# A change to a kernel

A Trainium2 kernel in raw Bass. Each change is traced through the code before it is run; then its result is given, and at the end why.

## The inputs

From the reference program:

~~~python
D_MODEL = 1024
BATCH = 1
SEQ = 256
DEPTH = 2
HEAD_DIM = 64
ROPE_THETA = 10000.0
Q_BLOCK = 128
MLA_HEADS = 4
MLA_NOPE = 64
MLA_ROPE = 32
MLA_V = 64
MLA_Q_LORA = 256
MLA_KV_LORA = 128
MOBA_HEADS = 6
MOBA_BLOCK = 256
MOBA_TOPK = 3
MOBA_Q_CHUNK = 32
DIL_HEADS = 6
DIL_PAIRS = ((128, 1), (512, 4), (2048, 16))
MLA_W = MLA_HEADS * MLA_V
MOBA_W = MOBA_HEADS * HEAD_DIM
DIL_W = DIL_HEADS * HEAD_DIM
MIX_W = MLA_W + MOBA_W + DIL_W
SPLITS = (MLA_Q_LORA, MLA_KV_LORA, MLA_ROPE, 3 * MOBA_W, 3 * DIL_W)
N_IN = sum(SPLITS)
N_EXPERTS = 64
N_GROUPS = 8
EXP_PER_GROUP = N_EXPERTS // N_GROUPS
TOP_K = 2
D_EXPERT = 256
MOE_BLOCK = 128
ALPHA = (2 * DEPTH) ** 0.25
BETA = (8 * DEPTH) ** -0.25
LN_EPS = 1e-5
RMS_EPS = 1e-6
kernel_name = "hymba_mla_moba_dilated_grouped_moe"
_drawn_inputs = setup_inputs
def setup_inputs(seed: int = 0) -> dict:
    key = jax.random.key(seed)
    ks = jax.random.split(key, 17)
    def nrm(k, shape, scale):
        return jax.random.normal(k, shape, jnp.float32) * scale
    x = nrm(ks[0], (BATCH, SEQ, D_MODEL), 1.0)
    col = jnp.concatenate([
        jnp.ones((MLA_Q_LORA + MLA_KV_LORA + MLA_ROPE + 2 * MOBA_W,), jnp.float32),
        jnp.full((MOBA_W,), BETA, jnp.float32),
        jnp.ones((2 * DIL_W,), jnp.float32),
        jnp.full((DIL_W,), BETA, jnp.float32)])
    w_in = nrm(ks[1], (DEPTH, D_MODEL, N_IN), D_MODEL ** -0.5) * col
    mla_q_norm = 1.0 + nrm(ks[2], (DEPTH, MLA_Q_LORA), 0.02)
    mla_w_uq = nrm(ks[3], (DEPTH, MLA_Q_LORA, MLA_HEADS * (MLA_NOPE + MLA_ROPE)), MLA_Q_LORA ** -0.5)
    mla_kv_norm = 1.0 + nrm(ks[4], (DEPTH, MLA_KV_LORA), 0.02)
    kv_col = jnp.tile(jnp.concatenate([jnp.ones((MLA_NOPE,), jnp.float32), jnp.full((MLA_V,), BETA, jnp.float32)]), MLA_HEADS)
    mla_w_ukv = nrm(ks[5], (DEPTH, MLA_KV_LORA, MLA_HEADS * (MLA_NOPE + MLA_V)), MLA_KV_LORA ** -0.5) * kv_col
    w_out = nrm(ks[6], (DEPTH, MIX_W, D_MODEL), MIX_W ** -0.5 * BETA)
    ln1_g = 1.0 + nrm(ks[7], (DEPTH, D_MODEL), 0.02)
    ln1_b = nrm(ks[8], (DEPTH, D_MODEL), 0.02)
    router_w = nrm(ks[9], (D_MODEL, N_EXPERTS), D_MODEL ** -0.5)
    router_b = nrm(ks[10], (N_EXPERTS,), 0.01)
    moe_w1 = nrm(ks[11], (DEPTH, N_EXPERTS, D_MODEL, D_EXPERT), D_MODEL ** -0.5)
    moe_w3 = nrm(ks[12], (DEPTH, N_EXPERTS, D_MODEL, D_EXPERT), D_MODEL ** -0.5)
    moe_w2 = nrm(ks[13], (DEPTH, N_EXPERTS, D_EXPERT, D_MODEL), D_EXPERT ** -0.5 * BETA)
    ln2_g = 1.0 + nrm(ks[14], (DEPTH, D_MODEL), 0.02)
    ln2_b = nrm(ks[15], (DEPTH, D_MODEL), 0.02)
    return {"x": x, "w_in": w_in, "mla_q_norm": mla_q_norm, "mla_w_uq": mla_w_uq,
            "mla_kv_norm": mla_kv_norm, "mla_w_ukv": mla_w_ukv, "w_out": w_out,
            "ln1_g": ln1_g, "ln1_b": ln1_b, "router_w": router_w, "router_b": router_b,
            "moe_w1": moe_w1, "moe_w3": moe_w3, "moe_w2": moe_w2,
            "ln2_g": ln2_g, "ln2_b": ln2_b}
def setup_inputs(seed=0):
    import zlib
    import numpy as np
    out = dict(_drawn_inputs(seed))
    spreads = {}
    factors = {'mla_q_norm': 8.0, 'mla_kv_norm': 8.0}
    for name, (base, spread) in spreads.items():
        noise = np.random.default_rng([zlib.crc32(name.encode()), seed]).standard_normal(out[name].shape)
        drawn = base * np.exp(spread * noise) if base else spread * noise
        out[name] = __import__('jax').numpy.asarray(drawn.astype(out[name].dtype))
    for name, factor in factors.items():
        out[name] = (out[name] * factor).astype(out[name].dtype)
    return out
~~~

## The kernel

This version passes the check below. Parts that the changes do not touch are left out, as marked.

~~~python
import numpy as np
DEPTH, SEQ, DM = 2, 256, 1024
P = 128
NT = SEQ // P
ROPE_THETA = 10000.0
MLA_HEADS, NOPE, ROPE, VDIM = 4, 64, 32, 64
Q_LORA, KV_LORA = 256, 128
HEADS, HD = 6, 64
GW = HEADS * HD
N_IN = Q_LORA + KV_LORA + ROPE + 6 * GW
QK = NOPE + ROPE
DC = DM // P
NE, NG, EPG, FE, TOP_K = 64, 8, 8, 256, 2
BLK = 32
NB = P // BLK
# ... lines 16 to 23 left out
W13, W2 = 2 * DC * FE, 2 * DM
# ... lines 25 to 55 left out
def program(nc, a, consts, const_at, out):
# ... lines 57 to 70 left out
    with ctx:
# ... lines 72 to 74 left out
        x = sb("x", NT * DM)[:, :].rearrange("p (t d) -> p t d", t=NT)
        small = sb("small", 416)
        iters = sb("iters", 1, I32)
        w13_even = sb("w13_even", NB * W13)
        w2_even = sb("w2_even", NB * W2)
        w13_mem = sb("w13_odd", NB * W13)
        w2_mem = sb("w2_odd", NB * W2)
        moe_mem = sb("moe", 4096)
        def w13_views(mem):
            return [mem[:, k * W13:(k + 1) * W13].rearrange("p (m c f) -> p m c f", m=2, c=DC) for k in range(NB)]
        def w2_views(mem):
            return [mem[:, k * W2:(k + 1) * W2].rearrange("p (c d) -> p c d", c=2) for k in range(NB)]
        w13_slots = [w13_views(w13_even), w13_views(w13_mem)]
        w2_slots = [w2_views(w2_even), w2_views(w2_mem)]
# ... lines 89 to 92 left out
            v = at[0][:, at[1]:at[1] + n]
            at[1] += n
            assert at[1] <= at[0].shape[1], at
            return v
        def w_block(n):
            return part(DC * n).rearrange("p (c n) -> p c n", c=DC)
        within(w13_even)
        w_blk = [w_block(n) for o, n in IN_COLS[:5]]
        within(w2_even)
        w_blk += [w_block(n) for o, n in IN_COLS[5:]]
        within(w13_mem)
        shared = part(2 * W13)
        w_out_half = [shared[:, (1 - h) * W13:(2 - h) * W13].rearrange("p (c n) -> p c n", c=DC) for h in range(2)]
        QUARTER = DC // 2 * GW
        t_sum = [[shared[:, (2 * (p % 2) + i) * QUARTER:(2 * (p % 2) + i + 1) * QUARTER].rearrange("p (c n) -> p c n", n=GW)
                  for i in range(2)] for p in range(3)]
        vg = [part(NT * GW).rearrange("p (t n) -> p t n", t=NT) for g in range(2)]
        q1, k1 = [part(3 * SEQ).rearrange("p (i t) -> p i t", i=3) for i in range(2)]
        def s_part():
            return part(DC // 2 * P).rearrange("p (c t) -> p c t", t=P)
        s1, s4 = s_part(), s_part()
        assert at[1] <= 3 * W13
        at[1] = 3 * W13
        qaT, kaT, q0, k0 = [part(3 * SEQ).rearrange("p (i t) -> p i t", i=3) for i in range(4)]
# ... lines 117 to 123 stand in the diff
        nrm = moe_mem[:, 2 * DM:3 * DM], moe_mem[:, DM:2 * DM]
        c0 = part(NT * C0).rearrange("p (t n) -> p t n", t=NT)
        w_uq = part(2 * MLA_HEADS * QK).rearrange("p (c n) -> p c n", c=2)
        w_ukv = part(MLA_HEADS * (NOPE + VDIM))
        ckvT = part(SEQ)
        rot = part(GW)
        roped = [part(GW) for i in range(2)]
        s2 = s_part()
        assert at[1] <= 3 * W2
        at[1] = 3 * W2
        cqT = part(2 * SEQ).rearrange("p (c t) -> p c t", c=2)
        qan, kan = [part(NT * MLA_HEADS * QK).rearrange("p (t n) -> p t n", t=NT) for i in range(2)]
        ln1_gb = w2_mem[:, 3 * W2:3 * W2 + 2 * DM].rearrange("p (v d) -> p v d", v=2)
        within(moe_mem)
        partial = part(NB * 2 * FE).rearrange("p (k n) -> p k n", k=NB)
        xg = part(DC * P).rearrange("p (c s) -> p c s", c=DC)
        chosen = part(NT * P).rearrange("p (t s) -> p t s", t=NT)
        gated = part(NT * P).rearrange("p (t s) -> p t s", t=NT)
        scatter = part(NT * P)
        gate, pos = [part(NT * NE).rearrange("p (t e) -> p t e", t=NT) for i in range(2)]
        eg, hn = partial[:, 0, 0:FE], partial[:, 0, FE:2 * FE]
        hT = partial[:, 1, 0:2 * P].rearrange("p (c s) -> p c s", c=2)
        y_rows = moe_mem[:, 2 * 2 * FE:2 * 2 * FE + DM]
        within(moe_mem)
# ... lines 148 to 158 left out
        assert at[1] <= DM
# ... lines 160 to 180 left out
        bank = [ctx.enter_context(nc.psum_tensor(f"bank{i}", [P, 512], F)) for i in range(8)]
        q_bank, r_bank, t_bank = [[bank[i] for i in of] for of in ((2, 1, 0), (3, 0, 1), (0, 2, 0))]
# ... lines 183 to 203 left out
        x_ready = Signal("x_ready", 4)
        xT_psum, xT_dve, xT_act = Signal("xT_psum", 8), Signal("xT_dve", 3), Signal("xT_act", 7)
        h_psum, h_act = Signal("h_psum", 2), Signal("h_act", 2)
        x_sums, w_sums, prod, copied, comb = (
# ... lines 208 to 218 left out
        mix_psum = Signal("mix_psum", 4)
# ... lines 220 to 222 left out
        z_ready, n_ready, y_set, y_seeded = (
            Signal("z_ready", 4), Signal("n_ready", 2), Signal("y_bits_set", 4), Signal("y_seeded", 4))
# ... lines 225 to 240 left out
        dve_step, dve_batch_step = Signal("dve_step"), Signal("dve_batch_step")
        def after(eng, l, sig, n):
            eng.wait_ge(sig.sem, l * sig.per_layer + (n + sig.start))
# ... lines 244 to 252 left out
        ln_gb = ln1_gb, ln2_gb
# ... lines 254 to 259 left out
        def _(sp):
# ... lines 261 to 263 left out
            for l in range(DEPTH):
# ... lines 265 to 267 left out
                        sp.dma_start(w_blk[b][:, 4 * h:4 * h + 4, :], w_in[l, :, h, :, o:o + n]
                                     ).then_inc((half_in if b == 0 and h == 0 else block_in[b]).sem, 16)
                def load_w_out(h):
                    sp.dma_start(w_out_half[h], w_out[l, :, :, h * 512:(h + 1) * 512]).then_inc(w_out_in[h].sem, 16)
                def load_w13(e, k, parity):
                    for m, w in enumerate((w1, w3)):
                        sp.dma_start(w13_slots[parity][k][:, m, :, :].rearrange("p c f -> p (c f)"),
                                     w[l * NE + e * NB + k]).then_inc(w13_in[parity][k].sem, 16)
                def load_w2(e, k, parity):
                    sp.dma_start(w2_slots[parity][k].rearrange("p c d -> p (c d)"),
                                 w2[l * NE + e * NB + k]).then_inc(w2_in[parity][k].sem, 16)
                b0 = batches_before(sp, base)
                sp.wait_ge(part_psum.sem, b0 * NB + (part_psum.start - NB))
                load_block(0)
                if l == 0:
                    sp.dma_start(x[:, 1, :], x_in[:, 1, :]).then_inc(x_loaded[1].sem, 16)
                load_block(1)
                load_block(2)
                sp.wait_ge(y2_psum.sem, b0 + y2_psum.start)
                sp.dma_start(w_uq, a["mla_w_uq"].rearrange("l (c p) n -> l p c n", p=P)[l]).then_inc(mla_w_in.sem, 16)
                sp.dma_start(w_ukv, a["mla_w_ukv"][l]).then_inc(mla_w_in.sem, 16)
                sp.dma_start(g_q, a["mla_q_norm"].rearrange("l (c p) -> l p c", p=P)[l],
                             allow_slow_non_contiguous=True).then_inc(mla_w_in.sem, 16)
                sp.dma_start(g_kv, a["mla_kv_norm"].rearrange("l (c p) -> l p c", p=P)[l],
# ... lines 292 to 299 stand in the diff
                for v, name in enumerate(("ln1_g", "ln1_b")):
                    sp.dma_start(g_cols[:, v, :], a[name].rearrange("l (p c) -> l p c", c=DC)[l]).then_inc(cols_in.sem, 16)
                    sp.dma_start(r_cols[:, v, :].rearrange("p (h c) -> p h c", h=2),
                                 a[name].rearrange("l (h p c) -> l p h c", h=2, c=4)[l]).then_inc(cols_in.sem, 16)
                    sp.dma_start(n2_cols[:, v, :].rearrange("p (h c) -> p h c", h=2),
                                 a[("ln2_g", "ln2_b")[v]].rearrange("l (h p c) -> l p h c", h=2, c=4)[l]
                                 ).then_inc(cols_in.sem, 16)
                after(sp, l, comb, 4)
                load_w13(0, 0, 0)
                load_w13(0, 1, 0)
                after(sp, l, upT_psum, 4)
                load_ln(sp, l, 0)
                after(sp, l, comb, 8)
                load_w13(0, 2, 0)
                load_w13(0, 3, 0)
                load_w_out(0)
                after(sp, l, s_psum, 10)
                load_w13(1, 3, 1)
                after(sp, l, ropT_psum, 8)
                load_w2(1, 2, 1)
                after(sp, l, prod, 20)
                load_w_out(1)
                after(sp, l, comb, 11)
                for k in range(3):
# ... lines 324 to 329 stand in the diff
                load_w13(1, 0, 1)
                load_w2(1, 1, 1)
                after(sp, l, z_psum, 2)
                load_w2(1, 0, 1)
                m, b0 = start_batches(sp, base, l)
                def load_first(j, back, e, parity):
                    for k in range(NB):
                        sp.wait_ge(part_psum.sem, (b0 + j) * NB + (part_psum.start + k + 1 - back))
                        plain(sp)
                        load_w13(e, k, parity)
                def load_batch(j, back, e, parity):
                    load_first(j, back, e, parity)
                    sp.wait_ge(y2_psum.sem, (b0 + j) + (y2_psum.start + 1 - back // NB))
                    plain(sp)
                load_first(2, 2 * NB, 2, 0)
                after(sp, l, x0_ready, 2)
                after(sp, l, x1_ready, 2)
                load_w2(1, 3, 1)
                sp.wait_ge(y2_psum.sem, b0 + (2 + y2_psum.start + 1 - 2))
                plain(sp)
                for k in range(NB):
                    load_w2(2, k, 0)
                load_batch(3, 2 * NB, 3, 1)
                for k in range(NB):
                    load_w2(3, k, 1)
                with sp.Fori(4, m, 2) as j_even:
                    for parity in range(2):
                        j = j_even + parity
                        load_batch(j, 2 * NB, j & (BATCHES - 1), parity)
                        for k in range(NB):
                            load_w2(j & (BATCHES - 1), k, parity)
                load_batch(m, 2 * NB, BATCHES - 2, 0)
                for k in range(NB):
                    load_w2(BATCHES - 2, k, 0)
                load_batch(m, NB, BATCHES - 1, 1)
                for h in range(2):
                    for k in range(NB):
                        e = l * NE + ((BATCHES - 1) * NB + k)
                        sp.dma_start(w2_slots[1][k][:, :, h * 512:(h + 1) * 512],
                                     w2[e].rearrange("p (c d) -> p c d", c=2)[:, :, h * 512:(h + 1) * 512]
                                     ).then_inc((w2_in[1][k] if h else w2_first_in).sem, 16)
                sp.wait_ge(part_psum.sem, (b0 + m) * NB + (part_psum.start + 2 * NB - 1))
                load_ln(sp, l, 1)
                sp.reg_add(base, base, m + 2)
            for t, h, sig, n in ((1, 0, out_dve, 1), (1, 1, out_dve, 2), (0, 1, out_pool, 1), (0, 0, out_dve, 3)):
                sp.wait_ge(sig.sem, n)
                cols = slice(h * 512, (h + 1) * 512)
                sp.dma_start(x_out[:, t, cols], x[:, t, cols]).then_inc(stored.sem, 16)
            sp.wait_ge(stored.sem, 4 * 16)
        @block.gpsimd
        def _(pool):
            nc.gpsimd.memset(small[:, 0:8], 1.0).then_inc(small_set.sem, 1)
            pool.wait_ge(block_in[0].sem, 16)
            pool.dma_start(CT[:, P:], consts[:, P:]).then_inc(consts_in.sem, 16)
            pool.wait_ge(consts_in.sem, 16)
            for l in range(DEPTH):
                def powers(i, lo, n):
                    after(pool, l, pow_in, i + 1)
                    nc.gpsimd.tensor_tensor(rstd[:, lo:lo + n], ms[:, lo:lo + n], const("minus_half", 0, n),
                                            ALU.pow).then_inc(pow_out.sem, 1)
# ... lines 390 to 395 stand in the diff
                    steps[0] += 1
                    ins.then_inc(pool_step.sem, 1)
                    after(pool, l, pool_step, steps[0])
                def by_column(v, h):
                    return r_cols[:, v, 4 * h:4 * h + 4].unsqueeze(2).broadcast_to([P, 4, NE])
                def total(first, out):
                    plink(first)
                    a0 = fold_mem[0]
                    plink(pt(a0[:, 0:2, :], a0[:, 0:2, :], a0[:, 2:4, :], ALU.add))
                    return pt(out, a0[:, 0, :], a0[:, 1, :], ALU.add)
                for h in range(2):
                    last = pt(fold_mem[h], router[:, 4 * h:4 * h + 4, :], by_column(1, h), ALU.mult)
                plink(last)
                plink(total(pt(fold_mem[0], fold_mem[0], fold_mem[1], ALU.add), fold_mem[1][:, 0, :]))
                for h in range(2):
                    last = pt(router[:, 4 * h:4 * h + 4, :], router[:, 4 * h:4 * h + 4, :], by_column(0, h), ALU.mult)
                plink(last)
                total(pt(fold_mem[0], router[:, 0:4, :], router[:, 4:8, :], ALU.add), fold_mem[0][:, 0, :]).then_inc(sums_ok.sem, 1)
                powers(1, 4, 1)
                powers(2, 5, 1)
                after(pool, l, xT_psum, 8)
                after(pool, l, n_ready, 2)
                after(pool, l, ln_in[0], 32)
                after(pool, l, routed, 1)
# ... lines 420 to 432 left out
            pt(x[:, 0, quarter], x[:, 0, quarter], ln2_gb[:, 0, quarter], ALU.mult).then_inc(pool_step.sem, 1)
            pool.wait_ge(pool_step.sem, DEPTH * POOL_STEPS + 1)
            pt(x[:, 0, quarter], x[:, 0, quarter], ln2_gb[:, 1, quarter], ALU.add).then_inc(out_pool.sem, 1)
        @block.tensor
        def _(pe):
# ... lines 438 to 450 left out
            for l in range(DEPTH):
# ... lines 452 to 485 left out
                def product(to, rows, weights, fresh):
# ... lines 487 to 489 left out
                    last.then_inc(prod.sem, 1)
                def quarter_rows(t, half):
                    return xT[:, half, t * P:(t + 1) * P]
                def product_1(p):
                    after(pe, l, block_in[2 * p + 1], 32)
                    if p == 2:
                        after(pe, l, comb, 8)
                    product(q_bank[p], quarter_rows(0, lower), w_blk[2 * p + 1][:, lower, :], True)
                def product_2(p):
                    if p == 1:
                        after(pe, l, comb, 3)
                    elif p == 2:
                        after(pe, l, copied, 6)
                    product(r_bank[p], quarter_rows(0, upper), w_blk[2 * p + 1][:, upper, :], True)
# ... lines 504 to 508 left out
                def product_5(p):
                    after(pe, l, comb, 4 * p + 1)
                    product(r_bank[p], s1, t_sum[p][0], True)
# ... lines 512 to 523 left out
                def product_3(p):
                    after(pe, l, comb, 4 * p + 2)
                    after(pe, l, x_sums, 4)
                    product(r_bank[p], s4, w_blk[2 * p + 2][:, upper, :], False)
# ... lines 528 to 535 left out
                def latent_scores():
                    after(pe, l, comb, 7)
# ... lines 538 to 550 left out
                def score_pair(i):
                    after(pe, l, s_masked, 2 * i)
                    g, j = divmod(i - MLA_HEADS // 2, 3)
                    q, k = [[of[g][64 * z:64 * z + 64, j, :] for z in range(2)] for of in (qT, kT)]
# ... lines 555 to 559 left out
                def turn_pair(i):
                    for z in range(2):
                        n = 2 * i + z
                        after(pe, l, p_done, n + 1)
                        if i:
                            after(pe, l, pT_sb, n - 1)
                        for j in range(3):
                            last = nc.tensor.transpose(pT_bank[z][:, j * P:(j + 1) * P],
                                                       probs[n % PROBS][:, j * P:(j + 1) * P], ident)
                        last.then_inc(pT_psum.sem, 1)
# ... lines 570 to 574 left out
                def value_pair(i):
                    after(pe, l, pT_sb, 2 * i + 2)
                    if i:
                        after(pe, l, o_sb, i)
                    for z in range(2):
                        mm(o_bank[64 * z:64 * z + 64, 0:SEQ], value(2 * i + z, 0), probsT[z][:, 0:SEQ],
                           start=True, stop=False)
                    for z in range(2):
                        last = mm(o_bank[64 * z:64 * z + 64, P:SEQ], value(2 * i + z, 1), probsT[z][:, SEQ:SK],
                                  start=False, stop=True)
                    last.then_inc(o_psum.sem, 1)
                def out_chunk(t, h, c):
                    if c == 0:
                        after(pe, l, *((comb, 11) if t == 0 else (s_masked, 2 * PAIRS)))
                    if t == 0:
                        if c == 0:
                            after(pe, l, w_out_in[h], 16)
                        after(pe, l, o_sb, c + 1)
                    last = mm(mix_bank[t][h][:, :], oT[:, c, t * P:(t + 1) * P], w_out_half[h][:, c, :],
                              start=c == 0, stop=c == DC - 1, skip_group_check=True)
                    if c == DC - 1:
                        last.then_inc(mix_psum.sem, 1)
# ... lines 597 to 647 left out
                turn_up(kan, 1)
                product_5(1)
                product_7(1)
                product_4(1)
                product_3(1)
                latent_scores()
                product_1(2)
                product_2(2)
                after(pe, l, ropT_sb, 4)
                turn_pair(0)
                score_pair(2)
                after(pe, l, s_masked, 4)
                turn(4)
                value_pair(0)
                product_6(2)
                product_5(2)
                turn_pair(1)
                score_pair(3)
                turn(5)
                value_pair(1)
                product_7(2)
                turn_pair(2)
                score_pair(4)
                turn(6)
# ... lines 672 to 680 stand in the diff
                after(pe, l, sums_ok, 1)
# ... lines 682 to 692 stand in the diff
                out_chunk(0, 0, 4)
                for c in range(3):
                    out_chunk(0, 1, c)
                turn_pair(6)
                out_chunk(0, 1, 3)
                out_chunk(0, 0, 5)
                value_pair(6)
                turn_pair(7)
                out_chunk(0, 1, 4)
                out_chunk(0, 1, 5)
                value_pair(7)
                out_chunk(0, 0, 6)
                out_chunk(0, 1, 6)
                out_chunk(0, 0, 7)
                out_chunk(0, 1, 7)
                def route(t, h):
                    after(pe, l, xT_act, 3 + 2 * t + h + 1)
                    if t == 1 and h == 0:
                        after(pe, l, z_lin, 1)
                    for c in range(4 * h, 4 * h + 4):
                        last = mm(bank[0][:, t * NE:(t + 1) * NE], xT[:, c, t * P:(t + 1) * P], router[:, c, :],
                                  start=c == 0, stop=c == DC - 1)
                    if h == 1:
                        last.then_inc(z_psum.sem, 1)
# ... lines 717 to 719 left out
                for c in range(4):
                    out_chunk(1, 0, c)
                transpose_z(0, 0)
                transpose_z(0, 1)
                for c in range(4, 7):
                    out_chunk(1, 0, c)
# ... lines 726 to 729 left out
                out_chunk(1, 0, 7)
                for c in range(5):
                    out_chunk(1, 1, c)
# ... lines 733 to 739 left out
                out_chunk(1, 1, 5)
                out_chunk(1, 1, 6)
                out_chunk(1, 1, 7)
# ... lines 743 to 864 left out
        def _(v):
# ... lines 866 to 875 left out
            for l in range(DEPTH):
# ... lines 877 to 893 left out
                def finish_rows(t):
                    after(v, l, xT_psum, 2 * t + 2)
                    after(v, l - 1, ln_in[1], 32)
                    for v_, op in ((0, ALU.mult), (1, ALU.add)):
                        for h in range(2):
                            cols = slice(h * 512, (h + 1) * 512)
                            last = tt(x[:, t, cols], x[:, t, cols], ln2_gb[:, v_, cols], op)
                            if v_ == 1:
                                last.then_inc(x_ready.sem, 1)
                        if v_ == 0:
                            link(last)
# ... lines 905 to 916 left out
                def combine(n, p, need, copies, to, one, other):
                    after(v, l, prod, 7 * p + need)
                    after(v, l, copied, 3 * p + copies)
                    signal(tt(to, one, other[:, 0:GW], ALU.add), comb, 4 * p + n)
                def spare(p, i):
                    return w_blk[2 * p + 1][:, i, :]
# ... lines 923 to 926 left out
                def rope_home(i):
                    if i >= 2:
                        after(v, l, ropT_psum, i - 1)
                    return roped[i % 2]
# ... lines 931 to 933 left out
                def weight_sum(p, n):
                    b00, b10 = [w_blk[2 * p + 1][:, half, :] for half in (lower, upper)]
                    b01, b11 = [w_blk[2 * p + 2][:, half, :] for half in (lower, upper)]
                    if n == 1:
                        after(v, l, block_in[2 * p + 1], 32)
                        after(v, l, block_in[2 * p + 2], 32)
                        ins = tt(t_sum[p][0], b01, b00, ALU.subtract)
                    elif n == 2:
                        ins = tt(t_sum[p][1], b11, t_sum[p][0], ALU.subtract)
                    elif n == 3:
                        ins = tt(b01, b11, b01, ALU.subtract)
                    else:
                        after(v, l, prod, 7 * p + 2)
                        ins = tt(b10, b10, t_sum[p][1], ALU.subtract)
                    signal(ins, w_sums, 4 * p + n)
                copy_xT(0)
                copy_xT(1)
                if l == 0:
                    nc.vector.memset(red[:, :], 0.0).then_inc(x_ready.sem, 4)
                    after(v, l, x_ready, 4)
                def squares(t):
                    after(v, l, h_act, t + 1)
                    for i, (o, n) in enumerate(((0, Q_LORA), (Q_LORA, KV_LORA))):
                        link(nc.vector.tensor_tensor_reduce(
                            out=rot[:, 0:n], in0=c0[:, t, o:o + n], in1=c0[:, t, o:o + n], scale=1.0, scalar=0.0,
                            op0=ALU.mult, op1=ALU.add, accum_out=sumsq[:, 2 * i + t:2 * i + t + 1]))
                after(v, l, xT_dve, 3)
                after(v, l, xT_act, 3)
                signal(tt(s1, quarter_rows(1, lower), quarter_rows(1, upper), ALU.add), x_sums, 1)
                signal(tt(s2, s1, quarter_rows(0, lower), ALU.subtract), x_sums, 2)
                signal(tt(s3, quarter_rows(0, lower), quarter_rows(1, lower), ALU.subtract), x_sums, 3)
                signal(tt(s4, quarter_rows(0, upper), s2, ALU.subtract), x_sums, 4)
                squares(0)
                weight_sum(0, 1)
                weight_sum(0, 2)
# ... lines 969 to 981 stand in the diff
                for t in range(NT):
                    link(rope(halves(kr[:, t, :], 1, ROPE // 2), halves(c0[:, t, Q_LORA + KV_LORA:C0], 1, ROPE // 2),
# ... lines 984 to 995 stand in the diff
                turn_rope(3, 0)
                for t in range(NT):
                    after(v, l, up_act, t + 1)
                    q_r = turned(qan, t).rearrange("p h (z d) -> p h z d", z=2)
                    signal(rope(q_r, q_r, halves(rot[:, 0:MLA_HEADS * ROPE], MLA_HEADS, ROPE // 2),
                                *tables(ROPE, t, MLA_HEADS)), up_dve, t + 1)
                def mask(n):
                    scale = (QK if n < MLA_HEADS else HD) ** -0.5
                    mask = "dilated" if n >= MLA_HEADS + HEADS else "causal"
                    after(v, l, s_psum, n + 1)
                    if n >= PROBS:
                        after(v, l, pT_psum, n - PROBS + 1)
                    for t, (lo, hi) in enumerate(((0, P), (P, SK))):
                        last = nc.vector.tensor_tensor_reduce(
                            out=probs[n % PROBS][:, lo:hi], in0=score_bank[n if n < MLA_HEADS else n % 2][:, lo:hi],
                            in1=const(mask, P if t == 0 else 0, SEQ),
                            scale=-scale, scalar=3e38, op0=ALU.add, op1=ALU.min,
                            accum_out=neg_max[:, 2 * n + t:2 * n + t + 1])
                    last.then_inc(s_masked.sem, 1)
                def scale_probs(n):
                    after(v, l, e_done, n + 1)
                    link(nc.vector.reciprocal(inv_sum[:, 2 * n:2 * n + 2], row_sum[:, 2 * n:2 * n + 2]))
                    for t, (lo, hi) in enumerate(((0, P), (P, SK))):
                        last = ts(probs[n % PROBS][:, lo:hi], probs[n % PROBS][:, lo:hi],
                                  inv_sum[:, 2 * n + t:2 * n + t + 1], None, ALU.mult)
                    last.then_inc(p_done.sem, 1)
# ... lines 1022 to 1036 stand in the diff
                mask(2)
                mask(3)
                scale_probs(0)
                scale_probs(1)
                combine(1, 2, 2, 1, spare(2, 3), spare(2, 0), r_bank[2])
                mask(4)
                mask(5)
                scale_probs(2)
                scale_probs(3)
                turn_rope(5, 0)
                weight_sum(2, 4)
                mask(6)
                mask(7)
                scale_probs(4)
                scale_probs(5)
                rope_home(6)
                turn_rope(6, 0, spare(2, 3))
                combine(2, 2, 4, 3, vg[1][:, 1, :], spare(2, 2), r_bank[2])
                mask(8)
                mask(9)
                scale_probs(6)
                scale_probs(7)
                after(v, l, prod, 20)
                rope_home(7)
                turn_rope(7, 1, q_bank[2][:, 0:GW])
                scale_probs(8)
                scale_probs(9)
                combine(3, 2, 7, 2, vg[1][:, 0, :], spare(2, 1), r_bank[2])
                mask(10)
                mask(11)
                scale_probs(10)
                scale_probs(11)
                for n in range(12, 16, 2):
                    mask(n)
# ... lines 1071 to 1076 stand in the diff
                nc.vector.tensor_copy(logit_bias, bank[7][:, NE:2 * NE]).then_inc(logit_bias_ok.sem, 1)
                def add_mix(t, h):
                    cols = slice(h * 512, (h + 1) * 512)
                    after(v, l, mix_psum, 2 * t + h + 1)
                    signal(stt(out=x[:, t, cols], in0=x[:, t, cols], scalar=float(ALPHA), in1=mix_bank[t][h][:, :],
                               op0=ALU.mult, op1=ALU.add), z_ready, 2 * t + h + 1)
                    return nc.vector.bn_stats(stats[:, t, h, :], x[:, t, cols])
                def moments(t, o, eps):
                    link(nc.vector.bn_aggr(mean_var[:, t, :], stats[:, t, 0:2, :].rearrange("p i s -> p (i s)")))
                    ts(ms[:, o:o + 1], mean_var[:, t, 1:2], eps, None, ALU.add).then_inc(pow_in.sem, 1)
                def center(turn, t, source, halves=(0, 1)):
                    after(v, l, ln_in[turn], 32)
                    for h in halves:
                        cols = slice(h * 512, (h + 1) * 512)
                        last = stt(out=x[:, t, cols], in0=source(h), scalar=mean_var[:, t, 0:1],
                                   in1=ln_gb[turn][:, 0, cols], op0=ALU.subtract, op1=ALU.mult)
                    link(last)
                def stretch(turn, t, ready, halves=(0, 1)):
                    o = 4 + 2 * turn + t
                    after(v, l, pow_out, 2 + 2 * turn + t)
                    for h in halves:
                        cols = slice(h * 512, (h + 1) * 512)
                        stt(out=x[:, t, cols], in0=x[:, t, cols], scalar=rstd[:, o:o + 1], in1=ln_gb[turn][:, 1, cols],
                            op0=ALU.mult, op1=ALU.add).then_inc(ready.sem, 1)
                def center_first(h):
                    after(v, l, xT_psum, 6)
                    after(v, l, n_ready, 1)
                    center(0, 0, lambda h: x[:, 0, h * 512:(h + 1) * 512], (h,))
                def scores(t):
                    after(v, l, pow_out, 2 + t)
                    link(ts(shift[:, t:t + 1], mean_var[:, t, 0:1], rstd[:, 4 + t:5 + t], -1.0, ALU.mult, ALU.mult))
# ... lines 1108 to 1138 left out
                def place(t):
                    after(v, l, rank_psum, t + 1)
                    link(stt(out=pos[:, t, :], in0=bank[1][:, t * NE:(t + 1) * NE], scalar=1.0, in1=key[:, t, :],
                             op0=ALU.add, op1=ALU.mult))
                    return choose_tile(0, t)
                def choose(e, b):
                    for t in range(NT):
                        last = choose_tile(e, t)
                    last.then_inc(chosen_ok.sem, 1)
                    v.wait_ge(chosen_ok.sem, b + 1)
                def weigh(e, b):
                    g = gate[:, :, bass.ds(e * NB, NB)].unsqueeze(3).broadcast_to([P, NT, NB, BLK])
                    for t in range(NT):
                        tt(gated[:, t, :].rearrange("p (k s) -> p k s", k=NB),
                           chosen[:, t, :].rearrange("p (k s) -> p k s", k=NB), g[:, t, :, :], ALU.mult)
                    here = pos[:, :, bass.ds(e * NB, NB)]
                    ts(here, here, -float(BLK), None, ALU.add).then_inc(gated_ok.sem, 1)
                    v.wait_ge(gated_ok.sem, b + 1)
                def copy_gathered(g):
                    v.wait_ge(gathered[0].sem, g + 1)
                    nc.vector.tensor_copy(xg[:, 0:4, :], bank[2][:, :].rearrange("p (c s) -> p c s", c=4)
                                          ).then_inc(xg_dve.sem, 1)
                for h in range(2):
                    link(add_mix(0, h))
# ... lines 1163 to 1168 stand in the diff
                link(add_mix(1, 0))
                signal(place(0), chosen_first, 1)
                weigh_scores(0)
                weights(0)
                center_first(0)
                link(add_mix(1, 1))
                moments(1, 5, LN_EPS)
                center_first(1)
                scores(1)
                select(1)
                stretch(0, 0, x0_ready, (0,))
                b0 = batches_before(v, base)
                place(1).then_inc(chosen_ok.sem, 1)
                v.wait_ge(chosen_ok.sem, b0 + 1)
                after(v, l, rank_psum, 3)
                link(nc.vector.tensor_reduce(red[:, 0:1], bank[0][:, 2 * NE:3 * NE], X, ALU.max))
                link(ts(v1[:, 0, 0:MAX_ROUNDS - 1], const("thresholds"), red[:, 0:1], None, ALU.is_lt))
                link(nc.vector.tensor_reduce(red[:, 1:2], v1[:, 0, 0:MAX_ROUNDS - 1], X, ALU.add))
                signal(ts(iters[:, :], red[:, 1:2], float(BATCHES), float(BATCHES - 2), ALU.mult, ALU.add), routed, 1)
                weigh_scores(1)
                stretch(0, 0, x0_ready, (1,))
                after(v, l, cols_in, 96)
                v.wait_ge(gathered[0].sem, b0 + 1)
                for c in range(4):
# ... lines 1193 to 1261 left out
        def _(act):
# ... lines 1263 to 1270 left out
            for l in range(DEPTH):
# ... lines 1272 to 1294 left out
                def take_roped(i, dst, t):
                    after(act, l, ropT_psum, i + 1)
                    copy(dst[:, :, t * P:(t + 1) * P],
                         turn_bank[i][:, 0:GW].rearrange("p (i t) -> p i t", i=3)).then_inc(ropT_sb.sem, 1)
                def copy_bank(p, n):
                    after(act, l, prod, 7 * p + 2 * n - 1)
# ... lines 1301 to 1303 left out
                def exps(n):
                    after(act, l, s_masked, n + 1)
                    for t, (lo, hi) in enumerate(((0, P), (P, SK))):
                        c = 2 * n + t
                        last = fn(probs[n % PROBS][:, lo:hi], probs[n % PROBS][:, lo:hi], ACT.Exp,
                                  bias=neg_max[:, c:c + 1], scale=-1.0, accum_out=row_sum[:, c:c + 1])
                    last.then_inc(e_done.sem, 1)
# ... lines 1311 to 1333 left out
                copy_bank(0, 3)
                take_roped(0, qT[0], 0)
                for t in range(NT):
                    after(act, l, up_psum, t + 1)
                    copy(qan[:, t, :], bank[6 + t][:, 0:MLA_HEADS * QK]
                         ).then_inc(up_act.sem, 1)
                take_roped(1, kT[0], 1)
                for t in range(NT):
                    after(act, l, up_psum, 2 + t + 1)
                    up = bank[6 + t][:, :].rearrange("p (h d) -> p h d", h=MLA_HEADS)
                    copy(kan[:, t, 0:PLAIN].rearrange("p (h d) -> p h d", h=MLA_HEADS), up[:, :, 0:NOPE])
                    copy(va[:, t, :, :], up[:, :, NOPE:NOPE + VDIM]).then_inc(up_act.sem, 1)
                copy_bank(1, 1)
                for i, dst in enumerate((qaT, kaT)):
                    take_roped(2 + i, (qT, kT)[i][0], 1 - i)
                    if i == 1:
                        copy_bank(1, 2)
                    for t in range(NT):
                        after(act, l, upT_psum, 2 * i + t + 1)
                        copy(dst[:, :, t * P:(t + 1) * P],
                             bank[6 + t][:, 0:GW].rearrange("p (i t) -> p i t", i=3)).then_inc(upT_sb.sem, 1)
                copy_bank(1, 3)
                exps(0)
                exps(1)
# ... lines 1358 to 1364 stand in the diff
                    take_turned(i)
                    take_roped(4 + i, (qT, kT)[i // 2][1], (1, 0, 0)[i])
                    exps(4 + 2 * i)
# ... lines 1368 to 1379 stand in the diff
                        exps(2 * i + 5)
                def route(t):
                    copy_xT(t, 1, 4 + 2 * t + 2)
                    after(act, l, z_lin, t + 1)
                    fn(ez[:, t, :], ez[:, t, :], ACT.Exp, scale=-1.0).then_inc(z_exp.sem, 1)
                    fn(nrm[t], x[:, t, :], ACT.Identity, scale=rstd[:, 4 + t:5 + t], bias=shift[:, t:t + 1]
                       ).then_inc(n_ready.sem, 1)
                def seed(t):
                    for h in range(2):
                        after(act, l, y_set, 2 * t + h + 1)
                        after(act, l, (x0_ready, x1_ready)[t], h + 1)
                        copy(Y[t][h][:, :], x[:, t, h * 512:(h + 1) * 512]).then_inc(y_seeded.sem, 1)
                copy_xT(0, 0, 5)
                route(0)
                copy_xT(1, 0, 7)
                route(1)
                m, b0 = start_batches(act, base, l)
                seed(0)
                def copy_gathered(g):
                    act.wait_ge(gathered[1].sem, g + 1)
                    copy(xg[:, 4:8, :], bank[3][:, :].rearrange("p (c s) -> p c s", c=4)).then_inc(xg_act.sem, 1)
                after(act, l, cols_in, 96)
                act.wait_ge(gathered[1].sem, b0 + 1)
                for c in range(4):
# ... lines 1404 to 1427 left out
def kernel(**inputs):
# ... lines 1429 to 1437 left out
    shape = (1, SEQ, DM)
# ... lines 1439 to 1442 left out
~~~

## The check

Each version is built for the chip and then run in the instruction-level simulator with its race detector on. The run must end, and the outputs must be finite and agree with the reference within bounds. A version can fail by a data race, a semaphore race, a deadlock, NaN or inf, wrong values, a read of memory that it has not written, or a refusal by the build. The simulator fills memory that was never written with NaN and refuses most reads of bytes that still belong to an earlier tile.

## Change 1, to the kernel above

~~~diff
--- before.py
+++ after.py
@@ -117,7 +117,7 @@
         qT, kT = (q0, q1), (k0, k1)
         va = part(NT * MLA_HEADS * VDIM).rearrange("p (t h d) -> p t h d", t=NT, h=MLA_HEADS)
         s3 = s_part()
-        ln2_gb = w13_mem[:, 2 * W13:2 * W13 + 2 * DM].rearrange("p (v d) -> p v d", v=2)
+        ln2_gb = w2_even[:, 3 * W2:3 * W2 + 2 * DM].rearrange("p (v d) -> p v d", v=2)
         within(w2_mem)
         xT = part(DC * SEQ).rearrange("p (c t) -> p c t", c=DC)
         oT = w2_mem[:, W2:2 * W2].rearrange("p (c t) -> p c t", c=DC)
@@ -292,8 +292,7 @@
                              allow_slow_non_contiguous=True).then_inc(mla_w_in.sem, 16)
                 for b in range(3, 7):
                     load_block(b)
-                load_w2(0, 3, 0)
-                after(sp, l, x_ready, 4)
+                after(sp, l, prod, 1)
                 sp.dma_start(router.rearrange("p (h c) e -> p h (c e)", h=2),
                              a["router_w"].rearrange("(h p c) e -> p h (c e)", h=2, c=4)).then_inc(router_in.sem, 16)
                 sp.dma_start(router_bias, a["router_b"].partition_broadcast(P)).then_inc(router_in.sem, 16)
@@ -324,6 +323,8 @@
                     load_w2(0, k, 0)
                 after(sp, l, o_psum, PAIRS)
                 load_w13(1, 2, 1)
+                after(sp, l, x_ready, 4)
+                load_w2(0, 3, 0)
                 after(sp, l, mix_psum, 3)
                 load_w13(1, 1, 1)
                 after(sp, l, mix_psum, 4)
@@ -390,6 +391,7 @@
                 powers(0, 0, 4)
                 after(pool, l, router_in, 32)
                 after(pool, l, cols_in, 96)
+                after(pool, l, comb, 8)
                 pt = nc.gpsimd.tensor_tensor
                 steps = [0]
                 def plink(ins):
@@ -672,9 +674,10 @@
                 value_pair(2)
                 product_4(2)
                 turn_pair(3)
-                value_pair(3)
                 product_3(2)
                 turn(7)
+                value_pair(3)
+                turn_pair(4)
                 after(pe, l, ropT_sb, 8)
                 score_pair(5)
                 pe.wait_ge(consts_in.sem, 16)
@@ -682,11 +685,12 @@
                 for v in range(2):
                     last = mm(bank[7][:, v * NE:(v + 1) * NE], const("ones"), fold_mem[v][:, 0, :], start=True, stop=True)
                 last.then_inc(sums_psum.sem, 1)
-                turn_pair(4)
+                out_chunk(0, 0, 0)
+                out_chunk(0, 0, 1)
+                value_pair(4)
                 score_pair(6)
-                value_pair(4)
-                for c in range(4):
-                    out_chunk(0, 0, c)
+                out_chunk(0, 0, 2)
+                out_chunk(0, 0, 3)
                 turn_pair(5)
                 score_pair(7)
                 value_pair(5)
@@ -969,13 +973,13 @@
                 squares(1)
                 ts(ms[:, 0:2], sumsq[:, 0:2], 1.0 / Q_LORA, RMS_EPS, ALU.mult, ALU.add)
                 ts(ms[:, 2:4], sumsq[:, 2:4], 1.0 / KV_LORA, RMS_EPS, ALU.mult, ALU.add).then_inc(pow_in.sem, 1)
+                combine(1, 0, 2, 1, rope_home(0), spare(0, 0), r_bank[0])
                 weight_sum(0, 3)
                 after(v, l, pow_out, 1)
                 for t in range(NT):
                     for i, (o, n) in enumerate(((0, Q_LORA), (Q_LORA, KV_LORA))):
                         last = ts(c0[:, t, o:o + n], c0[:, t, o:o + n], rstd[:, 2 * i + t:2 * i + t + 1], None, ALU.mult)
                 last.then_inc(c_norm.sem, 1)
-                combine(1, 0, 2, 1, rope_home(0), spare(0, 0), r_bank[0])
                 weight_sum(0, 4)
                 v.wait_ge(consts_in.sem, 16)
                 turn_rope(0, 0)
@@ -984,12 +988,8 @@
                               halves(rot[:, 0:ROPE], 1, ROPE // 2), *tables(ROPE, t, 1)))
                     nc.vector.tensor_copy(turned(kan, t),
                                           kr[:, t, :].unsqueeze(1).broadcast_to([P, MLA_HEADS, ROPE]))
-                if l:
-                    finish_rows(0)
                 combine(2, 0, 4, 3, rope_home(1), spare(0, 2), r_bank[0])
                 turn_rope(1, 1)
-                if l:
-                    finish_rows(1)
                 combine(3, 0, 6, 3, rope_home(2), spare(0, 2), t_bank[0])
                 turn_rope(2, 1)
                 combine(4, 0, 7, 2, rope_home(3), spare(0, 1), r_bank[0])
@@ -1022,15 +1022,14 @@
                 weight_sum(1, 1)
                 weight_sum(1, 2)
                 weight_sum(1, 3)
-                after(v, l, x_ready, 4)
                 combine(1, 1, 2, 1, vg[0][:, 0, :], spare(1, 0), r_bank[1])
                 weight_sum(1, 4)
                 weight_sum(2, 1)
+                weight_sum(2, 2)
+                weight_sum(2, 3)
                 combine(2, 1, 4, 3, rope_home(4), spare(1, 2), r_bank[1])
                 turn_rope(4, 1)
-                weight_sum(2, 2)
                 combine(3, 1, 6, 3, vg[0][:, 1, :], spare(1, 2), t_bank[1])
-                weight_sum(2, 3)
                 combine(4, 1, 7, 2, rope_home(5), spare(1, 1), r_bank[1])
                 mask(0)
                 mask(1)
@@ -1071,6 +1070,8 @@
                     mask(n + 1)
                     scale_probs(n)
                     scale_probs(n + 1)
+                if l:
+                    finish_rows(0)
                 after(v, l, sums_psum, 1)
                 stt(out=router, in0=bank[7][:, 0:NE].unsqueeze(1).broadcast_to([P, DC, NE]), scalar=-1.0 / DM, in1=router,
                     op0=ALU.mult, op1=ALU.add).then_inc(router_ok.sem, 1)
@@ -1163,6 +1164,8 @@
                 moments(0, 4, LN_EPS)
                 link(nc.vector.memset(find_one, BIG))
                 link(nc.vector.memset(find_mem, BIG))
+                if l:
+                    finish_rows(1)
                 after(v, l, router_in, 32)
                 scores(0)
                 select(0)
@@ -1358,7 +1361,6 @@
                 exps(2)
                 exps(3)
                 copy_bank(2, 1)
-                after(act, l, x_ready, 4)
                 for i in range(3):
                     if i:
                         copy_bank(2, i + 1)
@@ -1368,12 +1370,13 @@
                     take_output(i)
                     exps(5 + 2 * i)
                 take_turned(3)
+                take_roped(7, kT[1], 1)
                 take_output(3)
-                take_roped(7, kT[1], 1)
-                exps(10)
-                exps(11)
                 for i in range(4, 8):
                     take_turned(i)
+                    if i == 4:
+                        exps(10)
+                        exps(11)
                     take_output(i)
                     if i < 6:
                         exps(2 * i + 4)
~~~

### Trace

1. Hunks in diff order.
- `ln2_gb`: from `w13_mem[2*W13:]` to `w2_even[3*W2:]`.
- SP: the early `load_w2(0, 3, 0)` and `after(sp, l, x_ready, 4)` go; the router load waits `prod` 1.
- SP: `x_ready` 4, then `load_w2(0, 3, 0)`, come after `o_psum` PAIRS.
- Pool: new wait on `comb` 8 before the fold work.
- PE: `value_pair(3)`, `turn_pair(4)`, `value_pair(4)` and `out_chunk(0,0,0..3)` reordered.
- DVE: `combine(1,0)` goes before `weight_sum(0,3)` and `c_norm`.
- DVE: both `finish_rows` calls leave the start of the layer.
- DVE: `after(v, l, x_ready, 4)` deleted; `weight_sum(2,2)` and `(2,3)` earlier.
- DVE: `finish_rows(0)` before the `sums_psum` wait; `finish_rows(1)` after `moments(0,...)`.
- ACT: `x_ready` wait deleted; `take_roped(7)` before `take_output(3)`; `exps(10)`, `exps(11)` after `take_turned(4)`.

2. Space of `ln2_gb`. W2 = 2048, so it covers columns 6144..8191 of an 8192-column buffer: exactly slot 3. `w_blk[5]` and `w_blk[6]` take 2 × 8 × 384 = 6144 columns, ending where it begins. Slot 3 is next filled by `load_w2(0, 3, 0)`, now behind `x_ready` 4, which at l=1 counts all four adds that read `ln2_gb`. That overlap closes.

3. Filling `ln2_gb`. `load_ln(sp, l, 1)` waits `(b0 + m) * NB + (part_psum.start + 2 * NB - 1)`, the third part of batch m+1. The old space was odd w13 slot 2, which that count frees. The new space is even w2 slot 3, read by batch m's second product. Whether PE issues that product before the third part of batch m+1 stands in omitted lines; this remains open and carries no finding.

4. The old space. `vg` takes 1536 columns from 2*W13 and q1 the next 768, so old `ln2_gb` lay over `vg` and part of q1. This explains waits before `vg` combines and before ACT's `take_roped(4...)`. With the move that WAR reason is gone, so ACT's dropped wait closes. The DVE wait may have had another function; see step 8.

5. Weight sums. `weight_sum(2,2)` writes `t_sum[2][1]`, the memory of `t_sum[0][1]`. `combine(4, 0, 7, 2, ...)` earlier waits `prod` 7, so all p=0 products are done. `w_sums` still rises 8, 9, 10, 11, 12. Closed. `combine(1,0)` needs `prod` 2 and `copied` 1; before c_norm this would cycle only if PE or ACT needs c_norm earlier. Those PE and ACT lines are partly omitted, and `product_1`, `product_2` as printed do not wait on c_norm. No cycle is shown.

6. PE and ACT order. `turn(7)` precedes `value_pair(3)`, and ACT does `take_turned(3)`, `take_roped(7)`, `take_output(3)`, the same order. `turn_pair(4)` needs `p_done` 10 and `pT_sb` 8: `scale_probs(8)`, `(9)` and ACT's `take_turned(3)` do not need later PE work. `score_pair(5)` needs `ropT_sb` 8, given by `take_roped(7)`. `out_chunk(0,0,0)` needs `comb` 11, which DVE gives after `scale_probs(9)` once `prod` 21 is in; `product_3(2)` is already issued. `value_pair(4)` needs `pT_sb` 10, and ACT reaches `take_turned(4)` without exps(10). Then `mask(10)` has `s_psum` 11 from `score_pair(5)`. `score_pair(6)` needs `s_masked` 12, also reachable. No cycle.

7. SP. `x_ready` 4 at l=1 needs `finish_rows(1)`, after `add_mix(0, 0..1)`, hence `mix_psum` 2. Both w_out halves are loaded before that point on SP, so this wait is satisfiable. At l=0 the memset adds 4 at once. The router load after `prod` 1 depends on omitted placement of `router`; the new Pool `comb` 8 wait is satisfiable since DVE reaches `combine(4,1)` independently.

8. Does anything on DVE order `finish_rows(0)` before the reading of x in `add_mix(0, 0)` at l=1? The write is `last = tt(x[:, t, cols], x[:, t, cols], ln2_gb[:, v_, cols], op)` with `last.then_inc(x_ready.sem, 1)` for v_=1. Only the v_=0 pass is passed to `link`. Before the change, `after(v, l, x_ready, 4)` made DVE itself wait for these adds. That wait is deleted and no DVE wait on x_ready replaces it for layer 1.
After the add come `after(v, l, sums_psum, 1)`, the router `stt`, the `logit_bias` copy, and in the printed text `link(add_mix(0, h))`. Inside, the stt reading `in0=x[:, t, cols]` waits only `mix_psum` 1.

9. Could those two waits carry the order through another engine? `sums_psum` comes from PE behind `sums_ok`, a Pool chain starting from `comb` 8 and loads. `mix_psum` 1 comes from `out_chunk(0,0,7)`, behind `o_sb` 8, behind `o_psum`, `pT_sb`, and `p_done` 16. The last `p_done` is `scale_probs(15)`, issued before `finish_rows(0)`. `router_ok` comes after the adds, but PE's use of router is `route`, issued after `out_chunk(0,1,7)`. Thus neither path includes the adds' completion.

10. Is queue order enough? The Trainium skill's Vector engine page says the drain does not make a same-engine read-after-write safe, though it measures one intervening DVE operation as removing staleness. Here the h=1 add, router stt and copy intervene, so real data may be right. The check, however, has a race detector, and the program guards dependent DVE steps with `link`, `signal` or own-semaphore waits, even the first memset followed by `after(v, l, x_ready, 4)`. An unwaited write and read of `x[:, 0, 0:512]` is therefore a pair that no semaphore orders. Lines 1108 to 1138 are left out between definitions; no printed line supplies the wait.

11. `finish_rows(1)`: its adds are followed by `scores(0)`, which has `link(ts(shift...))`, a later DVE operation whose completion is waited. The pattern `link(last)` after two half writes shows that a later linked operation covers earlier ones. `add_mix(1,0)` follows that, so tile 1 closes. Tile 0 has no such link between the add and its read.

12. Weighing: the unguarded tile-0 read on DVE in layer 1 exists on every schedule and is the first fault met. Step 3's load and step 5's combine rest on omitted lines and rank lower. The forecast is a data race on `x[:, 0, :]` between the adds of `finish_rows(0)` and `add_mix(0, 0)`; the remaining doubt is whether the detector accepts same-queue order with operations between.

Verdict before the run: it fails with a data race (chance of passing: 27 in 100).

### Result

The version failed with a data race.

~~~text
RaceCondition: Single-core race (core 0)
READ(x) without proper synchronization with prior op WRITE(x) which is DVE instruction #732, but this READ is only synchronized with DVE instructions through #731.
Prior Instruction I-4119 : DVE TensorTensor wait:S[dve_step]>=142 out=[dt.float32@x_set:[[2048, 128], [1, 512]]] in=[dt.float32@x_set:[[2048, 128], [1, 512]], dt.float32@w2_even_set+7168:[[8192, 128], [1, 512]]] op=AluOpType.add  update:S[x_ready]++1
Current Instruction I-4125 : DVE TensorScalarPtr wait:S[mix_psum]>=5 out=[dt.float32@x_set:[[2048, 128], [1, 512]]] in=[dt.float32@x_set:[[2048, 128], [1, 512]], 1.4142135623730951, dt.float32@bank0_set:[[512, 128], [1, 512]]] op0=AluOpType.mult reverse0=False op1=AluOpType.add reverse1=False apply_transpose=False is_tensor_scalar_addr=False is_scalar_tensor_tensor=True is_tensor_tensor_scan=False negate_second_output=False  update:S[z_ready]++1
~~~

## Trying a fix

Step 8 found it. Write I-4119 (#732) is the tile-0, h=0 add of `finish_rows(0)`, reading the bias at `w2_even` 6144 + 1024 = 7168; read I-4125 is the `add_mix(0, 0)` stt, covered only through #731. The repair must make DVE await both adds.

~~~diff
--- before.py
+++ after.py
@@ -1160,4 +1160,5 @@
                     nc.vector.tensor_copy(xg[:, 0:4, :], bank[2][:, :].rearrange("p (c s) -> p c s", c=4)
                                           ).then_inc(xg_dve.sem, 1)
+                after(v, l, x_ready, 2)
                 for h in range(2):
                     link(add_mix(0, h))
~~~

At l=1 the wait asks for 4 + 2, exactly the two adds of `finish_rows(0)`, issued earlier, so it cannot block. At l=0 the memset already gave 4. The increments of `finish_rows(1)` follow the wait, so the count stays safe, and tile 1 is covered by the link in `scores(0)`. The remaining risk is a later fault hidden by this stop, such as the moved slot-3 load or the left-out lines. Chance of passing: 87 in 100.

The patched version passed the check.

The run confirms that DVE's wait for both tile-0 adds closes the race, and that tile 1 passes without an `x_ready` wait of its own. The try said that DVE must await both adds; that was too much. Only the h=0 add is read with no wait after it: the h=1 half is read in `add_mix(0, 1)`, after `link(add_mix(0, 0))` has made DVE wait for a `bn_stats` issued later than both adds. The h=1 add is awaited in the patch without need. It was not run on a chip. The patch cures the fault and keeps every move of change 1; it gives up only DVE's freedom to start `add_mix(0, 0)` before those adds complete. The feared fault in the moved slot-3 load did not appear, and the printed code shows no other place to mend.

## Why change 1 failed

The rule is that a read on the same engine (here DVE) needs a wait or an explicit drain that shows the write complete; that queue order alone is not enough comes from the message and the Trainium skill's Vector engine page. Before the change, `finish_rows(0)` stood ahead of `combine(2, 0, ...)`, and DVE's waits on its own work from there on, `after(v, l, x_ready, 4)` ahead of `combine(1, 1, ...)` among them, protected these lines. The page also measured that one intervening DVE operation removes the staleness; several intervene here, so likely only the checker objects; not run on a chip.

The trace in hindsight. Steps 8 to 10 decided it: step 8 found the unwaited read, step 9 ruled out an indirect path, and step 10 weighed the intervening operations. Steps 3, 5 and 7 rested partly on left-out lines: the batch products, PE and ACT order, and the place of `router`. The patched version keeps all three arrangements and passes, so in the simulator those doubts are settled. Step 11 cleared tile 1 through the linked `ts` of `scores(0)`; the patched version adds no `x_ready` wait for tile 1 and passes, which agrees with that step, though `select(0)` and the body of `link` are left out, so the run does not show that this link is the only one. Steps 11 and 12 were too wide about tile 0: step 11 found no link between the add and its read, and step 12 forecast the race on `x[:, 0, :]`, but `link(add_mix(0, 0))` stands between the h=1 add and its read, and the message names the first 512 columns only.

To carry over. When a change moves a write on an engine and drops the wait that followed it, check that each later reader on that same engine still comes after an explicit drain or some wait that implies the write's completion: on the write's own semaphore, on that of a later compute operation of the engine, or on another engine's signal that is itself ordered after the write.
